# Half-chunk weight splits in the mixer schedule, and the layer-1 head transposes moved from the output bank to the shared turn bank

A Trainium2 kernel in raw Bass, reviewed for correctness before it was run.

## The reference

~~~python
import math
import jax, jax.numpy as jnp
from jax import lax
import numpy as np
D_MODEL = 1024
BATCH = 1
SEQ = 256
DEPTH = 2
N_A_LAYERS = DEPTH // 2
N_B_LAYERS = DEPTH - N_A_LAYERS
A_HEADS = 16
A_HEAD_DIM = D_MODEL // A_HEADS
MOBA_BLOCK = 256
MOBA_TOPK = 3
MOBA_QCHUNK = 64
B_HEADS = 8
B_HEAD_DIM = D_MODEL // (2 * B_HEADS)
B_QBLOCK = 128
D_FF = 128 * (-(-8 * D_MODEL // (3 * 128)))
CONV_WIDTH = 3
ROPE_THETA = 500000.0
ROPE_FRACTION = 4
LN_EPS = 1e-5
SUBLN_EPS = 1e-5
DEEPNORM_ALPHA = (2 * DEPTH) ** 0.25
DEEPNORM_BETA = (8 * DEPTH) ** -0.25
kernel_name = "yoco_moba_diffattn_convffn_deepnorm"
def partial_rotary(x, positions):
    rot = x.shape[-1] // ROPE_FRACTION
    half = rot // 2
    inv_freq = 1.0 / (ROPE_THETA ** (jnp.arange(half, dtype=jnp.float32) * 2.0 / rot))
    ang = positions.astype(jnp.float32)[:, :, None] * inv_freq
    cos = jnp.cos(ang)[:, :, None, :].astype(x.dtype)
    sin = jnp.sin(ang)[:, :, None, :].astype(x.dtype)
    x1, x2, xp = x[..., :half], x[..., half:rot], x[..., rot:]
    return jnp.concatenate([x1 * cos - x2 * sin, x2 * cos + x1 * sin, xp], axis=-1)
def layer_norm(x, g, b):
    xf = x.astype(jnp.float32)
    mu = jnp.mean(xf, axis=-1, keepdims=True)
    var = jnp.mean(jnp.square(xf - mu), axis=-1, keepdims=True)
    return ((xf - mu) * lax.rsqrt(var + LN_EPS) * g + b).astype(x.dtype)
def conv_ffn(x, w_in, conv_w, conv_b, w_out):
    up, gate = jnp.split(x @ w_in, 2, axis=-1)
    up = lax.conv_general_dilated(
        up, conv_w[:, None, :], window_strides=(1,),
        padding=[(CONV_WIDTH - 1, 0)],
        dimension_numbers=("NWC", "WIO", "NWC"),
        feature_group_count=up.shape[-1]) + conv_b
    return (jax.nn.gelu(up) * gate) @ w_out
def moba_attention(q, k, v):
    B, H, S, Dh = q.shape
    nb = -(-S // MOBA_BLOCK)
    pad = nb * MOBA_BLOCK - S
    kb = jnp.pad(k, ((0, 0), (0, 0), (0, pad), (0, 0))).reshape(B, H, nb, MOBA_BLOCK, Dh)
    vb = jnp.pad(v, ((0, 0), (0, 0), (0, pad), (0, 0))).reshape(B, H, nb, MOBA_BLOCK, Dh)
    scale = Dh ** -0.5
    k_mean = jnp.mean(kb, axis=3)
    gate = jnp.einsum("bhsd,bhnd->bhsn", q, k_mean).astype(jnp.float32)
    q_block = jnp.arange(S) // MOBA_BLOCK
    past = jnp.arange(nb)[None, :] < q_block[:, None]
    gate = jnp.where(past, gate, -jnp.inf)
    topk = min(MOBA_TOPK, nb)
    _, sel = lax.top_k(gate, topk)
    sel_valid = sel < q_block[:, None]
    gather = jax.vmap(jax.vmap(lambda blocks, idx: blocks[idx]))
    def chunk(c):
        start = c * MOBA_QCHUNK
        qc = lax.dynamic_slice_in_dim(q, start, MOBA_QCHUNK, axis=2)
        selc = lax.dynamic_slice_in_dim(sel, start, MOBA_QCHUNK, axis=2)
        validc = lax.dynamic_slice_in_dim(sel_valid, start, MOBA_QCHUNK, axis=2)
        k_sel = gather(kb, selc)
        v_sel = gather(vb, selc)
        own = start // MOBA_BLOCK
        k_own = lax.dynamic_index_in_dim(kb, own, axis=2, keepdims=False)
        v_own = lax.dynamic_index_in_dim(vb, own, axis=2, keepdims=False)
        s_sel = jnp.einsum("bhqd,bhqjld->bhqjl", qc, k_sel).astype(jnp.float32) * scale
        s_sel = jnp.where(validc[..., None], s_sel, -jnp.inf).reshape(B, H, MOBA_QCHUNK, topk * MOBA_BLOCK)
        q_pos = start + jnp.arange(MOBA_QCHUNK)
        k_pos = own * MOBA_BLOCK + jnp.arange(MOBA_BLOCK)
        s_own = jnp.einsum("bhqd,bhld->bhql", qc, k_own).astype(jnp.float32) * scale
        s_own = jnp.where(k_pos[None, :] <= q_pos[:, None], s_own, -jnp.inf)
        p = jax.nn.softmax(jnp.concatenate([s_sel, s_own], axis=-1), axis=-1)
        p_sel = p[..., :topk * MOBA_BLOCK].reshape(B, H, MOBA_QCHUNK, topk, MOBA_BLOCK).astype(v.dtype)
        p_own = p[..., topk * MOBA_BLOCK:].astype(v.dtype)
        return (jnp.einsum("bhqjl,bhqjld->bhqd", p_sel, v_sel)
                + jnp.einsum("bhql,bhld->bhqd", p_own, v_own))
    outs = lax.map(chunk, jnp.arange(S // MOBA_QCHUNK))
    return outs.transpose(1, 2, 0, 3, 4).reshape(B, H, S, Dh)
def diff_attention(q1, q2, k1, k2, v, lam):
    S = q1.shape[2]
    scale = q1.shape[-1] ** -0.5
    k_pos = jnp.arange(S)
    def block(i):
        start = i * B_QBLOCK
        q1b = lax.dynamic_slice_in_dim(q1, start, B_QBLOCK, axis=2)
        q2b = lax.dynamic_slice_in_dim(q2, start, B_QBLOCK, axis=2)
        mask = k_pos[None, :] <= (start + jnp.arange(B_QBLOCK))[:, None]
        def attn_map(qb, kk):
            s = jnp.einsum("bhqd,bhkd->bhqk", qb, kk).astype(jnp.float32) * scale
            return jax.nn.softmax(jnp.where(mask, s, -jnp.inf), axis=-1)
        a = attn_map(q1b, k1) - lam * attn_map(q2b, k2)
        return jnp.einsum("bhqk,bhkd->bhqd", a.astype(v.dtype), v)
    outs = lax.map(block, jnp.arange(S // B_QBLOCK))
    B, H, _, Dv = v.shape
    return outs.transpose(1, 2, 0, 3, 4).reshape(B, H, S, Dv)
def setup_inputs(seed: int = 0) -> dict:
    key = jax.random.key(seed)
    ks = jax.random.split(key, 16)
    D = D_MODEL
    f32 = jnp.float32
    nrm = lambda k, shape, s: jax.random.normal(k, shape, f32) * s
    x = jax.random.normal(ks[0], (BATCH, SEQ, D), f32)
    offsets = jax.random.randint(ks[1], (BATCH, 1), 0, 1024, dtype=jnp.int32)
    positions = offsets + jnp.arange(SEQ, dtype=jnp.int32)[None, :]
    qkv_scale = jnp.concatenate([jnp.ones((2 * D,), f32), jnp.full((D,), DEEPNORM_BETA, f32)])
    a_w_qkv = nrm(ks[2], (N_A_LAYERS, D, 3 * D), D ** -0.5) * qkv_scale
    a_w_o = nrm(ks[3], (N_A_LAYERS, D, D), D ** -0.5 * DEEPNORM_BETA)
    kv_scale = jnp.concatenate([jnp.ones((D,), f32), jnp.full((D,), DEEPNORM_BETA, f32)])
    w_kv_shared = nrm(ks[4], (D, 2 * D), D ** -0.5) * kv_scale
    b_w_q = nrm(ks[5], (N_B_LAYERS, D, D), D ** -0.5)
    b_w_o = nrm(ks[6], (N_B_LAYERS, D, D), D ** -0.5 * DEEPNORM_BETA)
    b_lambda = nrm(ks[7], (N_B_LAYERS, 4, B_HEAD_DIM), 0.1)
    b_subln_g = 1.0 + nrm(ks[8], (N_B_LAYERS, 2 * B_HEAD_DIM), 0.02)
    ln_g = 1.0 + nrm(ks[9], (DEPTH, 2, D), 0.02)
    ln_b = nrm(ks[10], (DEPTH, 2, D), 0.02)
    ffn_w_in = nrm(ks[11], (DEPTH, D, 2 * D_FF), D ** -0.5)
    ffn_conv_w = nrm(ks[12], (DEPTH, CONV_WIDTH, D_FF), CONV_WIDTH ** -0.5)
    ffn_conv_b = nrm(ks[13], (DEPTH, D_FF), 0.01)
    ffn_w_out = nrm(ks[14], (DEPTH, D_FF, D), D_FF ** -0.5 * DEEPNORM_BETA)
    return {"x": x, "positions": positions, "a_w_qkv": a_w_qkv, "a_w_o": a_w_o,
            "w_kv_shared": w_kv_shared, "b_w_q": b_w_q, "b_w_o": b_w_o,
            "b_lambda": b_lambda, "b_subln_g": b_subln_g, "ln_g": ln_g, "ln_b": ln_b,
            "ffn_w_in": ffn_w_in, "ffn_conv_w": ffn_conv_w, "ffn_conv_b": ffn_conv_b,
            "ffn_w_out": ffn_w_out}
def reference(x, positions, a_w_qkv, a_w_o, w_kv_shared, b_w_q, b_w_o, b_lambda,
              b_subln_g, ln_g, ln_b, ffn_w_in, ffn_conv_w, ffn_conv_b, ffn_w_out):
    B, S, D = x.shape
    k1 = k2 = v_sh = None
    for layer in range(DEPTH):
        if layer < N_A_LAYERS:
            qkv = (x @ a_w_qkv[layer]).reshape(B, S, 3, A_HEADS, A_HEAD_DIM)
            q = partial_rotary(qkv[:, :, 0], positions).transpose(0, 2, 1, 3)
            k = partial_rotary(qkv[:, :, 1], positions).transpose(0, 2, 1, 3)
            v = qkv[:, :, 2].transpose(0, 2, 1, 3)
            o = moba_attention(q, k, v).transpose(0, 2, 1, 3).reshape(B, S, D)
            x = layer_norm(DEEPNORM_ALPHA * x + o @ a_w_o[layer], ln_g[layer, 0], ln_b[layer, 0])
        else:
            j = layer - N_A_LAYERS
            if j == 0:
                kv = x @ w_kv_shared
                kk = partial_rotary(kv[..., :D].reshape(B, S, 2 * B_HEADS, B_HEAD_DIM), positions)
                kk = kk.reshape(B, S, B_HEADS, 2, B_HEAD_DIM)
                k1 = kk[:, :, :, 0].transpose(0, 2, 1, 3)
                k2 = kk[:, :, :, 1].transpose(0, 2, 1, 3)
                v_sh = kv[..., D:].reshape(B, S, B_HEADS, 2 * B_HEAD_DIM).transpose(0, 2, 1, 3)
            lambda_init = 0.8 - 0.6 * math.exp(-0.3 * layer)
            lp = b_lambda[j].astype(jnp.float32)
            lam = jnp.exp(jnp.sum(lp[0] * lp[1])) - jnp.exp(jnp.sum(lp[2] * lp[3])) + lambda_init
            qq = partial_rotary((x @ b_w_q[j]).reshape(B, S, 2 * B_HEADS, B_HEAD_DIM), positions)
            qq = qq.reshape(B, S, B_HEADS, 2, B_HEAD_DIM)
            q1 = qq[:, :, :, 0].transpose(0, 2, 1, 3)
            q2 = qq[:, :, :, 1].transpose(0, 2, 1, 3)
            o = diff_attention(q1, q2, k1, k2, v_sh, lam).astype(jnp.float32)
            o = o * lax.rsqrt(jnp.mean(jnp.square(o), axis=-1, keepdims=True) + SUBLN_EPS)
            o = (o * b_subln_g[j] * (1.0 - lambda_init)).astype(x.dtype)
            o = o.transpose(0, 2, 1, 3).reshape(B, S, D)
            x = layer_norm(DEEPNORM_ALPHA * x + o @ b_w_o[j], ln_g[layer, 0], ln_b[layer, 0])
        f = conv_ffn(x, ffn_w_in[layer], ffn_conv_w[layer], ffn_conv_b[layer], ffn_w_out[layer])
        x = layer_norm(DEEPNORM_ALPHA * x + f, ln_g[layer, 1], ln_b[layer, 1])
    return x
_drawn_inputs = setup_inputs
def setup_inputs(seed=0):
    import zlib
    import numpy as np
    out = dict(_drawn_inputs(seed))
    spreads = {}
    factors = {'b_subln_g': 23.923, 'ffn_conv_b': 8.0}
    for name, (base, spread) in spreads.items():
        noise = np.random.default_rng([zlib.crc32(name.encode()), seed]).standard_normal(out[name].shape)
        drawn = base * np.exp(spread * noise) if base else spread * noise
        out[name] = __import__('jax').numpy.asarray(drawn.astype(out[name].dtype))
    for name, factor in factors.items():
        out[name] = (out[name] * factor).astype(out[name].dtype)
    return out
~~~

## The kernel before

This version passed the check below.

Parts that the change does not touch are left out, as marked.

~~~python
import math
from contextlib import ExitStack
import concourse.bass as bass
import numpy as np
from concourse import mybir
F32 = mybir.dt.float32
F32R = mybir.dt.float32r
I32 = mybir.dt.int32
ALU = mybir.AluOpType
ACT = mybir.ActivationFunctionType
AX = mybir.AxisListType
P = 128
RING = 3
CHUNK = 2048
MASKED = -1e30
SUM_EPS = 1e-5
ROPE_THETA = 500000.0
TWO_PI = 2.0 * math.pi
ROUND = 1.5 * 2.0 ** 23
def two_pi_pieces():
    rest, pieces = TWO_PI, []
    for _ in range(3):
# ... lines 23 to 27 left out
STEPS = {
# ... lines 29 to 38 left out
    "probT_out": ("ACT", 0.45),
    "pv": ("PE", 0.7),
    "square": ("ACT", 0.7),
    "mean": ("DVE", 0.15),
    "subln": ("DVE", 0.5),
    "outT": ("PE", 0.2),
    "out_hi": ("ACT", 0.3),
    "out_lo": ("DVE", 0.4),
    "wo": ("PE", 1.3),
    "split_hi": ("ACT", 1.85),
    "split_lo": ("DVE", 2.25),
}
HOP = 0.12
PATIENCE = {"split_hi": 4.0, "split_lo": 4.0, "drain": 1.0, "rope": 2.0}
def mixer_schedule(layer, first_chunk):
    A = layer == 0
    after = {}
    def add(step, *needs):
        after[step] = [n for n in needs if n in after]
    chunk = lambda cg, kt: first_chunk + 2 * cg + kt // 4
    products = [("proj", 0, kt, 0) for kt in range(8)] + [("proj", 1, kt, 0) for kt in range(4)]
    products += [("proj", 0, kt, 1) for kt in range(8)] + [("proj", 1, kt, 1) for kt in range(4)]
    products += [("proj", cg, kt, st) for cg in range(1, 6) for kt in range(4 if cg == 1 else 0, 8) for st in range(2)]
    products += [("wo", kt, st) for kt in range(4) for st in range(2)]
    products += [("wo", kt, st) for st in range(2) for kt in range(4, 8)]
    previous = None
    uses = {}
    for step in products:
        c = chunk(*step[1:3]) if step[0] == "proj" else first_chunk + 12 + step[1] // 2
        uses[c] = step
    pair = lambda m: m // 2 if A else m
    for c in range(first_chunk + RING, first_chunk + 17):
        after[("split_hi", c)], after[("split_lo", c)] = [], [("split_hi", c)]
    for step in products:
        c = chunk(*step[1:3]) if step[0] == "proj" else first_chunk + 12 + step[1] // 2
        add(step, ("split_lo", c))
        if previous:
            after[step].append(previous)
        previous = step
    for c in range(first_chunk + RING, first_chunk + 17):
        after[("split_hi", c)].append(uses[c - RING])
    for cg in range(6):
        after[("drain", cg)] = [("proj", cg, 7, 1)]
        if cg + 2 < 6:
            after[("proj", cg + 2, 0, 0)].append(("drain", cg))
        if cg % 3 < 2:
            after[("rope", cg)] = [("drain", cg)]
            for f in range(2):
                after[("qkT", cg, f)] = [("rope", cg)]
                after[("qkT_out", cg, f)] = [("qkT", cg, f)]
# ... lines 89 to 91 left out
    for m in range(16):
        g, f = m // 8, m // 4 % 2
        after[("scores", m)] = [("qkT_out", 3 * g, f), ("qkT_out", 3 * g + 1, f)]
        add(("mask", m), ("scores", m), ("exp", m - 2))
        if m >= 2:
            after[("scores", m)].append(("mask", m - 2))
        add(("exp", m), ("mask", m), ("probT", m - 4 if A else m // 2 - 2))
        k = m if A else m // 2
        if A or m % 2:
            add(("norm", k), ("exp", m), ("mean", k - 4))
            add(("probT", k), ("norm", k))
            add(("probT_out", k), ("probT", k), ("pv", k - 2))
            add(("pv", k), ("probT_out", k), ("drain", 3 * g + 2), ("out_lo", pair(k) - 1))
            if not A:
                add(("square", k), ("pv", k))
                add(("mean", k), ("square", k))
                add(("subln", k), ("mean", k), ("outT", k - 1))
                add(("outT", k), ("subln", k))
            if not A or m % 2:
                add(("out_hi", pair(k)), ("pv", k) if A else ("outT", k))
                add(("out_lo", pair(k)), ("out_hi", pair(k)))
    for kt in range(8):
        for st in range(2):
            after[("wo", kt, st)].append(("out_lo", kt))
    kinds = {}
    for step in after:
        kinds.setdefault(step[0], []).append(step)
    for kind, steps in kinds.items():
        if kind not in ("proj", "wo"):
            steps.sort()
        if kind == "split_hi" or kind == "split_lo":
            steps.sort(key=lambda s: s[1])
    order = {"PE": [], "ACT": [], "DVE": []}
    free = dict.fromkeys(order, 0.0)
    end = {}
    turn_bank_free = 0.0
    products_left = list(products)
    waiting = {k: list(v) for k, v in kinds.items() if k not in ("proj", "wo")}
    def ready(step):
        times = [0.0]
        for n in after[step]:
            if n not in end:
                return None
            times.append(end[n] + (0.0 if STEPS[n[0]][0] == STEPS[step[0]][0] else HOP))
        if step[0] in ("qkT", "probT"):
            if turn_bank_free is None:
                return None
            times.append(turn_bank_free + HOP)
        return max(times)
    while products_left or any(waiting.values()):
        best = None
        for kind, steps in waiting.items():
            if steps and (r := ready(steps[0])) is not None:
                engine = STEPS[kind][0]
# ... lines 146 to 152 left out
            if best is None or key < best[0]:
                best = (key, products_left[0], start)
        _, step, start = best
        engine, takes = STEPS[step[0]]
        if step[0] == "norm" and not A:
            takes = 1.1
        (products_left if step[0] in ("proj", "wo") else waiting[step[0]]).pop(0)
        free[engine] = end[step] = start + takes
        order[engine].append(step)
        if step[0] in ("qkT", "probT"):
            turn_bank_free = None
        elif step[0] in ("qkT_out", "probT_out"):
            turn_bank_free = end[step]
    return order
def yoco_trunk(nc, x, positions, a_w_qkv, a_w_o, w_kv_shared, b_w_q, b_w_o, b_lambda, b_subln_g,
               ln_g, ln_b, ffn_w_in, ffn_conv_w, ffn_conv_b, ffn_w_out, out):
    SEQ, D = x.shape[1], x.shape[2]
    LAYERS = ln_g.shape[0]
    DFF = ffn_w_out.shape[1]
    ST, KT = SEQ // P, D // P
    FT = DFF // P
    GROUPS = FT // 2
    HALF = D // 2
    ALPHA = (2 * LAYERS) ** 0.25
    SCALE = 64 ** -0.5
    LAMBDA_INIT = 0.8 - 0.6 * math.exp(-0.3 * (LAYERS // 2))
    ROT = 8
    assert (SEQ, D, LAYERS, FT % 2) == (256, 1024, 2, 0)
    QKV_CHUNKS, WO_CHUNKS = 12, 4
    LAYER_CHUNKS = QKV_CHUNKS + WO_CHUNKS + 3 * GROUPS
    CHUNKS = LAYERS * LAYER_CHUNKS
    MAPS = 16
    schedule = [mixer_schedule(layer, layer * LAYER_CHUNKS) for layer in range(LAYERS)]
    fills = [(layer,) + step for layer in range(LAYERS) for step in schedule[layer]["PE"]
             if step[0] in ("qkT", "probT")]
    fill_of = {fill: n for n, fill in enumerate(fills)}
    def ffn_chunk(layer, i, which):
        base = layer * LAYER_CHUNKS + QKV_CHUNKS + WO_CHUNKS
        if which == 2:
            return base + 3 * i + 2 if isinstance(i, int) and i == GROUPS - 1 else base + 3 * i + 4
        return base + 3 * i - 1 + which if not isinstance(i, int) or i > 0 else base + which
    with ExitStack() as ctx:
        def sb(name, shape, dt=F32):
            return ctx.enter_context(nc.sbuf_tensor(name, shape, dt))
        def sem(name):
            return ctx.enter_context(nc.semaphore(name))
# ... lines 199 to 256 left out
        def bank(name):
            return ctx.enter_context(nc.psum_tensor(name, [P, 512], F32))
# ... lines 259 to 269 left out
        angle_done, sines_done, lam_dot_done, lam_exp_done = (
            sem("angle_done"), sem("sines_done"), sem("lam_dot_done"), sem("lam_exp_done"))
        pool_step, act_step, dve_step = sem("pool_step"), sem("act_step"), sem("dve_step")
        xT_filled, xhi_done, xlo_done = sem("xT_filled"), sem("xhi_done"), sem("xlo_done")
        cols_filled, cols_drained = sem("cols_filled"), sem("cols_drained")
        proj_drained, rope_done = sem("proj_drained"), sem("rope_done")
        turn_filled, turn_drained = sem("turn_filled"), sem("turn_drained")
        scores_done, max_done, exp_done, norm_done = (
            sem("scores_done"), sem("max_done"), sem("exp_done"), sem("norm_done"))
        pv_done, squares_done, eps_done, mean_sq_done, rms_done, head_done, headT_done = (
            sem("pv_done"), sem("squares_done"), sem("eps_done"), sem("mean_sq_done"), sem("rms_done"), sem("head_done"),
            sem("headT_done"))
        ohi_done, olo_done = sem("ohi_done"), sem("olo_done")
        y0_done, var_done, std_done, norm_x_done = sem("y0_done"), sem("var_done"), sem("std_done"), sem("norm_x_done")
        up0_done, gate0_done = sem("up0_done"), sem("gate0_done")
        tap_done, conv_done, gelu_done, hidden_done = sem("tap_done"), sem("conv_done"), sem("gelu_done"), sem("hidden_done")
        hhi_done, hlo_done = sem("hhi_done"), sem("hlo_done")
        block = ctx.enter_context(nc.Block())
        @block.sync
        def _(sp):
            def load_x(st):
                sp.dma_start(xs[:, st, :], x[0, st * P:(st + 1) * P, :]).then_inc(x_in[st], 16)
            load_x(0)
            def load(c, slot, dst, src):
                if not isinstance(c, int) or c >= RING:
                    sp.wait_ge(lo_done, c - RING + 1)
                sp.dma_start(dst(raw[slot][:, :]), src).then_inc(raw_in[slot], 16)
            for layer in range(LAYERS):
                base = layer * LAYER_CHUNKS
# ... lines 299 to 338 left out
        def _(pool):
# ... lines 340 to 361 left out
            for b in (0, 2):
                nc.gpsimd.affine_select(causal[:, b * P:(b + 1) * P], causal[:, b * P:(b + 1) * P],
                                        pattern=[[-1, P]], compare_op=ALU.is_ge, fill=MASKED, base=0,
                                        channel_multiplier=1).then_inc(consts_done, 1)
            pool.wait_ge(lo_done, RING)
            for n in range(2 * LAYERS):
                if n % 2 == 0:
# ... lines 369 to 373 left out
                if n == 2:
                    for p in range(MAPS // 2):
                        pool.wait_ge(mean_sq_done, p + 1)
                        nc.gpsimd.tensor_tensor(rms_inv[:, p % 2, :], mean_sq[:, p % 2, :], minus_half[:, :],
                                                ALU.pow).then_inc(rms_done, 1)
                for st in range(ST):
                    pool.wait_ge(var_done, ST * n + st + 1)
                    nc.gpsimd.tensor_tensor(std_inv[:, st:st + 1], var_eps[:, st:st + 1], minus_half[:, 0:1],
                                            ALU.pow).then_inc(std_done, 1)
        @block.scalar
        def _(act):
            def split_hi(c, slot, round_of):
                act.wait_ge(raw_in[slot], round_of)
                if not isinstance(c, int) or c >= RING:
                    act.wait_ge(chunk_used, c - RING + 1)
                nc.scalar.activation(w_hi[slot][:, :], raw[slot][:, :], ACT.Copy).then_inc(hi_done, 1)
            def split_static(c):
                if c < CHUNKS:
                    split_hi(c, c % RING, 16 * (c // RING + 1))
            def xT_hi_part(n, fills=range(4)):
                for f in fills:
                    act.wait_ge(xT_filled, 4 * n + f + 1)
                    st, half = divmod(f, 2)
                    nc.scalar.activation(xT_hi[:, 4 * half:4 * half + 4, st * P:(st + 1) * P],
                                         side[f][:, :].rearrange("p (k q) -> p k q", k=4),
                                         ACT.Copy).then_inc(xhi_done, 1)
            xT_hi_part(0, (0, 1))
            split_static(0)
            xT_hi_part(0, (2, 3))
            split_static(1)
            split_static(2)
            act.wait_ge(angle_done, 1)
            nc.scalar.activation(sines[:, 0], angle[:, :, :], ACT.Sin)
            nc.scalar.activation(sines[:, 1], angle[:, :, :], ACT.Sin, scale=0.5).then_inc(sines_done, 1)
            act.wait_ge(lam_dot_done, 1)
            nc.scalar.activation(lam_exp[:, :], lam_dot[:, :], ACT.Exp).then_inc(lam_exp_done, 1)
            for layer in range(LAYERS):
                base = layer * LAYER_CHUNKS
                for kind, m, *rest in schedule[layer]["ACT"]:
                    if kind == "split_hi":
                        split_static(m)
                    elif kind == "drain":
                        g, mat = divmod(m, 3)
                        act.wait_ge(chunk_used, base + 2 * m + 2)
                        if mat < 2 and (layer, g) != (0, 0):
                            before = (layer, "qkT", m - 3, 1) if g else (layer - 1, "qkT", m + 3, 1)
                            act.wait_ge(turn_filled, fill_of[before] + 1)
                        for st in range(ST):
                            dst = rows[mat][:, st, :] if mat < 2 else v_rows[:, st, g * HALF:(g + 1) * HALF]
                            nc.scalar.activation(dst, wide[2 * (m % 2) + st][:, :], ACT.Copy).then_inc(proj_drained, 1)
                    elif kind == "qkT_out":
                        (g, mat), f = divmod(m, 3), rest[0]
                        act.wait_ge(turn_filled, fill_of[(layer, "qkT", m, f)] + 1)
                        nc.scalar.activation(headT[mat][:, 4 * g + 2 * f:4 * g + 2 * f + 2, :],
                                             turn_bank[:, :].rearrange("p (k q) -> p k q", k=2),
                                             ACT.Copy).then_inc(turn_drained, 1)
                    elif kind == "exp":
                        if layer == 0 and m == 0:
                            act.wait_ge(cols_filled, 1)
                            for n in range(LAYERS):
                                last = nc.scalar.activation(conv_cols[:, n, :], out_bank[:, 4 * FT * n:4 * FT * (n + 1)],
                                                            ACT.Copy)
                            last.then_inc(cols_drained, 1)
                        act.wait_ge(max_done, MAPS * layer + m + 1)
                        if layer == 0 and m >= 4:
                            act.wait_ge(turn_filled, fill_of[(0, "probT", m - 4)] + 1)
                        elif layer == 1:
                            before = (1, "probT", m // 2 - 2) if m >= 4 else (0, "probT", MAPS - 4 + m)
                            act.wait_ge(turn_filled, fill_of[before] + 1)
                        for q, (lo, hi) in enumerate(((0, P), (P, 3 * P))):
                            last = nc.scalar.activation(probs[:, m % 4, lo:hi], masked[:, m % 2, lo:hi], ACT.Exp,
# ... lines 445 to 447 left out
                    elif kind == "probT_out":
                        act.wait_ge(turn_filled, fill_of[(layer, "probT", m)] + 1)
                        if layer == 0 and m >= 2:
                            act.wait_ge(pv_done, m - 1)
                        elif layer == 1:
                            act.wait_ge(pv_done, MAPS + m - 1)
                        nc.scalar.activation(probsT[:, m % 2, :], turn_bank[:, 0:3 * P], ACT.Copy).then_inc(turn_drained, 1)
                    elif kind == "square":
                        act.wait_ge(pv_done, MAPS + m + 1)
                        if m >= 2:
                            act.wait_ge(head_done, m - 1)
                        for st in range(ST):
                            last = nc.scalar.activation(squares[:, st, :], out_bank[:, st * P:(st + 1) * P], ACT.Square,
                                                        accum_out=mean_sq[:, m % 2, st:st + 1])
                        last.then_inc(squares_done, 1)
                    elif kind == "out_hi" and layer == 0:
                        act.wait_ge(pv_done, 2 * m + 2)
                        nc.scalar.activation(oT_hi[:, m, :], out_bank[:, 0:SEQ], ACT.Copy).then_inc(ohi_done, 1)
                    elif kind == "out_hi":
                        act.wait_ge(headT_done, m + 1)
                        nc.scalar.activation(oT_hi[:, m, :], out_bank[:, SEQ:2 * SEQ], ACT.Copy,
                                             scale=sub_gain[:, 0:1]).then_inc(ohi_done, 1)
                xT_hi_part(2 * layer + 1)
                split_static(base + QKV_CHUNKS + WO_CHUNKS + 1)
                split_static(base + QKV_CHUNKS + WO_CHUNKS + 2)
                def ffn_group(i, peeled):
                    t = GROUPS * layer + i
                    cu, cg = ffn_chunk(layer, i, 0), ffn_chunk(layer, i, 1)
                    at = 1 if peeled == "loop" else i
                    slot_u, slot_g = ffn_chunk(layer, at, 0) % RING, ffn_chunk(layer, at, 1) % RING
                    def split_after(c, slot):
                        if peeled == "loop":
                            first = ffn_chunk(layer, 1, 0) + {slot_u: 0, slot_g: 1}.get(slot, 2) + RING
# ... lines 481 to 483 left out
                    for tt in range(2):
                        if tt == 0:
                            act.wait_ge(up0_done, t + 1)
                        else:
                            act.wait_ge(chunk_used, cu + 1)
                        nc.scalar.activation(conv[:, tt, :], up_bank[tt][:, 0:SEQ], ACT.Identity,
                                             scale=conv_cols[:, layer, bass.ds(2 * FT + 2 * i + tt, 1)],
                                             bias=conv_cols[:, layer, bass.ds(3 * FT + 2 * i + tt, 1)]
                                             ).then_inc(tap_done, 1)
                    for tt in range(2):
                        act.wait_ge(conv_done, 2 * t + tt + 1)
                        if peeled == "loop" or t > 0:
                            act.wait_ge(hidden_done, 2 * t + tt - 1)
                        nc.scalar.activation(gelu[:, tt, :], conv[:, tt, :], ACT.Gelu_apprx_tanh).then_inc(gelu_done, 1)
                    split_after(cu, slot_u)
# ... lines 499 to 501 left out
                    for tt in range(2):
                        act.wait_ge(hidden_done, 2 * t + tt + 1)
                        if tt == 0 and peeled == "loop":
                            act.wait_ge(chunk_used, cg + 2)
                        nc.scalar.activation(into[:, tt, :], hidden[:, tt, :], ACT.Copy).then_inc(hhi_done, 1)
                    if peeled == "last":
                        split_after(cg, slot_g)
# ... lines 509 to 520 left out
        def _(dve):
            steps = {"n": 0, "i": None, "from": 0, "per": 0}
            def link(ins):
                steps["n"] += 1
                ins.then_inc(dve_step, 1)
                if steps["i"] is None:
                    dve.wait_ge(dve_step, steps["n"])
                else:
                    dve.wait_ge(dve_step, steps["n"] + (steps["i"] - 1) * steps["per"])
            def split_lo(c, slot):
                dve.wait_ge(hi_done, c + 1)
                nc.vector.tensor_tensor(w_lo[slot][:, :], raw[slot][:, :], w_hi[slot][:, :].bitcast(F32),
                                        ALU.subtract).then_inc(lo_done, 1)
            def split_static(c):
                if c < CHUNKS:
                    split_lo(c, c % RING)
            def xT_lo_part(n, fills):
                for f in fills:
                    dve.wait_ge(xhi_done, 4 * n + f + 1)
                    st, half = divmod(f, 2)
                    part = (slice(None), slice(4 * half, 4 * half + 4), slice(st * P, (st + 1) * P))
                    nc.vector.tensor_tensor(xT_lo[part], side[f][:, :].rearrange("p (k q) -> p k q", k=4),
                                            xT_hi[part].bitcast(F32), ALU.subtract).then_inc(xlo_done, 1)
            def residual(n, st):
                if st == 0:
# ... lines 546 to 554 left out
            def layer_norm(n, st):
# ... lines 556 to 559 left out
                nc.vector.tensor_scalar(var_eps[:, st:st + 1], moments[:, st, 1:2], SUM_EPS, None,
                                        ALU.add).then_inc(var_done, 1)
                if st == 0:
                    dve.wait_ge(norm_in, 32 * (n // 2 + 1))
# ... lines 564 to 569 left out
                for half in range(2):
                    cols = slice(half * HALF, (half + 1) * HALF)
                    nc.vector.scalar_tensor_tensor(xs[:, st, cols], xs[:, st, cols], std_inv[:, st:st + 1],
                                                   shift[:, n % 2, cols], ALU.mult, ALU.add).then_inc(norm_x_done, 1)
            xT_lo_part(0, (0, 1))
            split_static(0)
# ... lines 576 to 603 left out
            link(nc.vector.tensor_tensor(lam_prod[:, :, :], lam_in[:, :, :].rearrange("p (a b) d -> p a b d", b=2)[:, :, 0, :],
                                         lam_in[:, :, :].rearrange("p (a b) d -> p a b d", b=2)[:, :, 1, :], ALU.mult))
            nc.vector.tensor_reduce(lam_dot[:, :], lam_prod[:, :, :], AX.X, ALU.add).then_inc(lam_dot_done, 1)
            nc.vector.tensor_scalar(sub_gain[:, :], sub_g[:, :], 1.0 - LAMBDA_INIT, None, ALU.mult)
            dve.wait_ge(sines_done, 1)
# ... lines 609 to 613 left out
            link(last)
            dve.wait_ge(lam_exp_done, 1)
            link(nc.vector.tensor_tensor(neg_lam[:, :], lam_exp[:, 1:2], lam_exp[:, 0:1], ALU.subtract))
            link(nc.vector.tensor_scalar(neg_lam[:, :], neg_lam[:, :], LAMBDA_INIT, None, ALU.subtract))
            dve.wait_ge(consts_done, 3 + ROT)
            for layer in range(LAYERS):
                base = layer * LAYER_CHUNKS
                for kind, m, *rest in schedule[layer]["DVE"]:
                    if kind == "split_lo":
                        split_static(m)
                    elif kind == "rope":
                        dve.wait_ge(proj_drained, 12 * layer + 2 * m + 2)
                        for st in range(ST):
                            heads = rows[m % 3][:, st, :].rearrange("p (h d) -> p h d", d=64)
                            def over_heads(table, a, b):
                                return table[:, st, a:b].unsqueeze(1).broadcast_to([P, KT, b - a])
                            nc.vector.tensor_tensor(rot_a[:, st], heads[:, :, 0:2 * ROT],
                                                    over_heads(cos2, 0, 2 * ROT), ALU.mult)
                            nc.vector.tensor_tensor(rot_b[:, st, :, 0:ROT], heads[:, :, ROT:2 * ROT],
# ... lines 633 to 658 left out
                    elif kind == "norm":
# ... lines 660 to 669 left out
                        nc.vector.scalar_tensor_tensor(eps_sq[:, m % 4, :], sums[:, a, :], SUM_EPS, sums[:, a, :],
                                                       ALU.mult, ALU.mult).then_inc(eps_done, 1)
                    elif kind == "mean":
                        dve.wait_ge(squares_done, m + 1)
                        dve.wait_ge(eps_done, m + 1)
                        nc.vector.scalar_tensor_tensor(mean_sq[:, m % 2, :], mean_sq[:, m % 2, :], 1.0 / P,
                                                       eps_sq[:, m % 4, :], ALU.mult, ALU.add).then_inc(mean_sq_done, 1)
                    elif kind == "subln":
                        dve.wait_ge(rms_done, m + 1)
                        if m >= 1:
                            dve.wait_ge(headT_done, m)
                        for st in range(ST):
                            last = nc.vector.tensor_scalar(head_out[:, st, :], out_bank[:, st * P:(st + 1) * P],
                                                           rms_inv[:, m % 2, st:st + 1], None, ALU.mult)
                        last.then_inc(head_done, 1)
                    elif kind == "out_lo":
                        dve.wait_ge(ohi_done, 8 * layer + m + 1)
                        if layer == 0:
                            nc.vector.tensor_tensor(oT_lo[:, m, :], out_bank[:, 0:SEQ], oT_hi[:, m, :].bitcast(F32),
                                                    ALU.subtract).then_inc(olo_done, 1)
                        else:
                            nc.vector.scalar_tensor_tensor(oT_lo[:, m, :], out_bank[:, SEQ:2 * SEQ], sub_gain[:, 0:1],
                                                           oT_hi[:, m, :].bitcast(F32), ALU.mult,
                                                           ALU.subtract).then_inc(olo_done, 1)
                residual(2 * layer, 0)
                layer_norm(2 * layer, 0)
                residual(2 * layer, 1)
                xT_lo_part(2 * layer + 1, (0, 1))
                layer_norm(2 * layer, 1)
                xT_lo_part(2 * layer + 1, (2, 3))
                split_static(base + QKV_CHUNKS + WO_CHUNKS + 1)
                split_static(base + QKV_CHUNKS + WO_CHUNKS + 2)
                def ffn_group(i, peeled):
# ... lines 703 to 705 left out
                    slot_u, slot_g = ffn_chunk(layer, at, 0) % RING, ffn_chunk(layer, at, 1) % RING
                    def split_after(c, slot):
                        if peeled == "loop":
                            split_lo(c + RING, slot)
                        else:
                            split_static(c + RING)
                    for tt in range(2):
# ... lines 713 to 716 left out
                        nc.vector.scalar_tensor_tensor(conv[:, tt, 2:SEQ], up_bank[tt][:, 0:SEQ - 2],
                                                       conv_cols[:, layer, bass.ds(2 * i + tt, 1)],
                                                       conv[:, tt, 2:SEQ], ALU.mult, ALU.add).then_inc(conv_done, 1)
                    split_after(cu, slot_u)
                    for tt in range(2):
# ... lines 722 to 743 left out
                LINKS = 2
# ... lines 745 to 762 left out
        def _(pe):
# ... lines 764 to 780 left out
            for layer in range(LAYERS):
                base = layer * LAYER_CHUNKS
                for kind, m, *rest in schedule[layer]["PE"]:
# ... lines 784 to 815 left out
                    elif kind == "scores":
# ... lines 817 to 822 left out
                        if layer == 0 and m == 0:
                            pe.wait_ge(small_in, 16 * 8)
                            for n in range(LAYERS):
                                last = nc.tensor.transpose(out_bank[:, 4 * FT * n:4 * FT * (n + 1)], conv_rows[:, n, :],
                                                           ident[0:4 * FT, 0:4 * FT])
                            last.then_inc(cols_filled, 1)
                        if j >= 2:
                            pe.wait_ge(max_done, j - 1)
                        bank_ = score_bank[m % 2]
                        nc.tensor.matmul(bank_[:, 0:P], qT[:, 0:P], kT[:, 0:P], start=True, stop=True)
                        nc.tensor.matmul(bank_[:, P:3 * P], qT[:, P:2 * P], kT[:, :], start=True,
                                         stop=True).then_inc(scores_done, 1)
                    elif kind == "probT":
                        n = fill_of[(layer, "probT", m)]
                        slot = m % 4 if layer == 0 else 2 * (m % 2)
                        pe.wait_ge(norm_done, (0 if layer == 0 else MAPS) + m + 1)
                        pe.wait_ge(turn_drained, n)
                        for b in range(3):
                            last = nc.tensor.transpose(turn_bank[:, b * P:(b + 1) * P], probs[:, slot, b * P:(b + 1) * P],
                                                       ident[:, :])
                        last.then_inc(turn_filled, 1)
                    elif kind == "pv":
                        pe.wait_ge(turn_drained, fill_of[(layer, "probT", m)] + 1)
                        if layer == 0 and m % 8 == 0 or layer == 1 and m % 4 == 0:
                            g = m // 8 if layer == 0 else m // 4
                            pe.wait_ge(proj_drained, 12 * layer + 6 * g + 6)
                        pT = probsT[:, m % 2, :]
                        if layer == 0:
                            if m == 0:
                                pe.wait_ge(cols_drained, 1)
                            if m % 2 == 0 and m >= 2:
                                pe.wait_ge(olo_done, m // 2)
                            part = out_bank[64 * (m % 2):64 * (m % 2) + 64, :]
                            nc.tensor.matmul(part[:, 0:SEQ], v_rows[:, 0, 64 * m:64 * m + 64], pT[:, 0:SEQ], start=True,
                                             stop=False)
                            nc.tensor.matmul(part[:, P:SEQ], v_rows[:, 1, 64 * m:64 * m + 64], pT[:, SEQ:3 * P],
                                             start=False, stop=True).then_inc(pv_done, 1)
                        else:
                            pe.wait_ge(olo_done, 8 + m)
                            v = [v_rows[:, st, P * m:P * (m + 1)] for st in range(ST)]
                            nc.tensor.matmul(out_bank[:, 0:P], pT[:, 0:P], v[0], start=True, stop=True)
                            nc.tensor.matmul(out_bank[:, P:SEQ], pT[:, P:SEQ], v[0], start=True, stop=False)
                            nc.tensor.matmul(out_bank[:, P:SEQ], pT[:, SEQ:3 * P], v[1], start=False,
                                             stop=True).then_inc(pv_done, 1)
                    elif kind == "outT":
                        pe.wait_ge(head_done, m + 1)
                        for st in range(ST):
                            last = nc.tensor.transpose(out_bank[:, SEQ + st * P:SEQ + (st + 1) * P], head_out[:, st, :],
                                                       ident[:, :])
                        last.then_inc(headT_done, 1)
                    elif kind == "wo":
                        kt, st = m, rest[0]
                        c = base + QKV_CHUNKS + kt // 2
                        if st == 0:
                            pe.wait_ge(olo_done, 8 * layer + kt + 1)
                            if kt % 2 == 0:
                                pe.wait_ge(lo_done, c + 1)
                            if kt == 0:
                                pe.wait_ge(proj_drained, 12 * layer + 12)
                        rs = slice(st * P, (st + 1) * P)
                        for half in range(2):
                            cols = slice((2 * (kt % 2) + half) * HALF, (2 * (kt % 2) + half + 1) * HALF)
                            last = product(wide[2 * st + half][:, :], oT_hi[:, kt, rs], oT_lo[:, kt, rs],
                                           w_hi[c % RING][:, cols], w_lo[c % RING][:, cols], kt == 0, kt == KT - 1)
# ... lines 887 to 891 left out
                for b in range(4):
                    nc.tensor.matmul(wide[b][:, :], zeros[:, 0:P], zeros[:, :], start=True, stop=True)
                pe.wait_ge(xlo_done, 8 * layer + 8)
                def features(banks, slot, free, done0):
                    for tt in range(2):
                        if free is not None:
                            pe.wait_ge(*free[tt])
                        for kt in range(KT):
                            cols = slice(kt * 2 * P + tt * P, kt * 2 * P + (tt + 1) * P)
                            last = product(banks[tt][:, 0:SEQ], w_hi[slot][:, cols], w_lo[slot][:, cols],
                                           xT_hi[:, kt, :], xT_lo[:, kt, :], kt == 0, kt == KT - 1)
                        last.then_inc(done0 if tt == 0 else chunk_used, 1)
                def second_product(i, slot, sts, final=False):
                    if 0 in sts:
                        pe.wait_ge(lo_done, ffn_chunk(layer, i, 2) + 1)
                        pe.wait_ge(hlo_done, 2 * (GROUPS * layer + i) + 2)
                    b = 1 if final else 0
                    for st in sts:
# ... lines 910 to 938 left out
_INS = ["x", "positions", "a_w_qkv", "a_w_o", "w_kv_shared", "b_w_q", "b_w_o", "b_lambda", "b_subln_g", "ln_g",
        "ln_b", "ffn_w_in", "ffn_conv_w", "ffn_conv_b", "ffn_w_out"]
def kernel(**inputs):
# ... lines 942 to 945 left out
    for name in _INS:
        a = np.ascontiguousarray(inputs[name])
        arrays[f"in_{name}"] = a
        args.append(nc.dram_tensor(f"in_{name}", a.shape, mybir.dt.from_np(a.dtype), kind="ExternalInput").ap())
    shape = inputs["x"].shape
    args.append(nc.dram_tensor("out_0", shape, F32, kind="ExternalOutput").ap())
# ... lines 952 to 955 left out
~~~

## The change

The change cuts each 2048-column weight split of the mixer phase into two halves, so that ACT and DVE can fit attention steps between them. It also moves the second layer's head transposes out of `out_bank` into `turn_bank`, as a third kind of counted fill beside `qkT` and `probT`. The next head's value product can then start once `subln` has read the previous one, instead of waiting for its transposed output to be drained. The schedule model is extended to match, including the Pool delay between `mean` and `subln`.

~~~diff
--- before.py
+++ after.py
@@ -44,11 +44,12 @@
     "outT": ("PE", 0.2),
     "out_hi": ("ACT", 0.3),
     "out_lo": ("DVE", 0.4),
     "wo": ("PE", 1.3),
-    "split_hi": ("ACT", 1.85),
-    "split_lo": ("DVE", 2.25),
+    "split_hi": ("ACT", 0.96),
+    "split_lo": ("DVE", 1.15),
 }
+TURN_FILLS = ("qkT", "probT", "outT")
 HOP = 0.12
 PATIENCE = {"split_hi": 4.0, "split_lo": 4.0, "drain": 1.0, "rope": 2.0}
 def mixer_schedule(layer, first_chunk):
     A = layer == 0
@@ -67,17 +68,18 @@
         c = chunk(*step[1:3]) if step[0] == "proj" else first_chunk + 12 + step[1] // 2
         uses[c] = step
     pair = lambda m: m // 2 if A else m
     for c in range(first_chunk + RING, first_chunk + 17):
-        after[("split_hi", c)], after[("split_lo", c)] = [], [("split_hi", c)]
+        for half in range(2):
+            after[("split_hi", c, half)], after[("split_lo", c, half)] = [], [("split_hi", c, 1)]
     for step in products:
         c = chunk(*step[1:3]) if step[0] == "proj" else first_chunk + 12 + step[1] // 2
-        add(step, ("split_lo", c))
+        add(step, ("split_lo", c, 1))
         if previous:
             after[step].append(previous)
         previous = step
     for c in range(first_chunk + RING, first_chunk + 17):
-        after[("split_hi", c)].append(uses[c - RING])
+        after[("split_hi", c, 0)].append(uses[c - RING])
     for cg in range(6):
         after[("drain", cg)] = [("proj", cg, 7, 1)]
         if cg + 2 < 6:
             after[("proj", cg + 2, 0, 0)].append(("drain", cg))
@@ -100,9 +102,9 @@
         if A or m % 2:
             add(("norm", k), ("exp", m), ("mean", k - 4))
             add(("probT", k), ("norm", k))
             add(("probT_out", k), ("probT", k), ("pv", k - 2))
-            add(("pv", k), ("probT_out", k), ("drain", 3 * g + 2), ("out_lo", pair(k) - 1))
+            add(("pv", k), ("probT_out", k), ("drain", 3 * g + 2), ("out_lo", pair(k) - 1) if A else ("subln", k - 1))
             if not A:
                 add(("square", k), ("pv", k))
                 add(("mean", k), ("square", k))
                 add(("subln", k), ("mean", k), ("outT", k - 1))
@@ -118,10 +120,8 @@
         kinds.setdefault(step[0], []).append(step)
     for kind, steps in kinds.items():
         if kind not in ("proj", "wo"):
             steps.sort()
-        if kind == "split_hi" or kind == "split_lo":
-            steps.sort(key=lambda s: s[1])
     order = {"PE": [], "ACT": [], "DVE": []}
     free = dict.fromkeys(order, 0.0)
     end = {}
     turn_bank_free = 0.0
@@ -132,9 +132,11 @@
         for n in after[step]:
             if n not in end:
                 return None
             times.append(end[n] + (0.0 if STEPS[n[0]][0] == STEPS[step[0]][0] else HOP))
-        if step[0] in ("qkT", "probT"):
+            if step[0] == "subln" and n[0] == "mean":
+                times[-1] += 0.9
+        if step[0] in TURN_FILLS:
             if turn_bank_free is None:
                 return None
             times.append(turn_bank_free + HOP)
         return max(times)
@@ -158,11 +160,11 @@
             takes = 1.1
         (products_left if step[0] in ("proj", "wo") else waiting[step[0]]).pop(0)
         free[engine] = end[step] = start + takes
         order[engine].append(step)
-        if step[0] in ("qkT", "probT"):
+        if step[0] in TURN_FILLS:
             turn_bank_free = None
-        elif step[0] in ("qkT_out", "probT_out"):
+        elif step[0] in ("qkT_out", "probT_out") or not A and step[0] == "out_lo":
             turn_bank_free = end[step]
     return order
 def yoco_trunk(nc, x, positions, a_w_qkv, a_w_o, w_kv_shared, b_w_q, b_w_o, b_lambda, b_subln_g,
                ln_g, ln_b, ffn_w_in, ffn_conv_w, ffn_conv_b, ffn_w_out, out):
@@ -183,9 +185,9 @@
     CHUNKS = LAYERS * LAYER_CHUNKS
     MAPS = 16
     schedule = [mixer_schedule(layer, layer * LAYER_CHUNKS) for layer in range(LAYERS)]
     fills = [(layer,) + step for layer in range(LAYERS) for step in schedule[layer]["PE"]
-             if step[0] in ("qkT", "probT")]
+             if step[0] in TURN_FILLS]
     fill_of = {fill: n for n, fill in enumerate(fills)}
     def ffn_chunk(layer, i, which):
         base = layer * LAYER_CHUNKS + QKV_CHUNKS + WO_CHUNKS
         if which == 2:
@@ -275,11 +277,10 @@
         proj_drained, rope_done = sem("proj_drained"), sem("rope_done")
         turn_filled, turn_drained = sem("turn_filled"), sem("turn_drained")
         scores_done, max_done, exp_done, norm_done = (
             sem("scores_done"), sem("max_done"), sem("exp_done"), sem("norm_done"))
-        pv_done, squares_done, eps_done, mean_sq_done, rms_done, head_done, headT_done = (
-            sem("pv_done"), sem("squares_done"), sem("eps_done"), sem("mean_sq_done"), sem("rms_done"), sem("head_done"),
-            sem("headT_done"))
+        pv_done, squares_done, eps_done, mean_sq_done, rms_done, head_done = (
+            sem("pv_done"), sem("squares_done"), sem("eps_done"), sem("mean_sq_done"), sem("rms_done"), sem("head_done"))
         ohi_done, olo_done = sem("ohi_done"), sem("olo_done")
         y0_done, var_done, std_done, norm_x_done = sem("y0_done"), sem("var_done"), sem("std_done"), sem("norm_x_done")
         up0_done, gate0_done = sem("up0_done"), sem("gate0_done")
         tap_done, conv_done, gelu_done, hidden_done = sem("tap_done"), sem("conv_done"), sem("gelu_done"), sem("hidden_done")
@@ -381,16 +382,20 @@
                     nc.gpsimd.tensor_tensor(std_inv[:, st:st + 1], var_eps[:, st:st + 1], minus_half[:, 0:1],
                                             ALU.pow).then_inc(std_done, 1)
         @block.scalar
         def _(act):
-            def split_hi(c, slot, round_of):
+            def split_hi(c, slot, round_of, parts=(slice(0, CHUNK),), last=True):
                 act.wait_ge(raw_in[slot], round_of)
                 if not isinstance(c, int) or c >= RING:
                     act.wait_ge(chunk_used, c - RING + 1)
-                nc.scalar.activation(w_hi[slot][:, :], raw[slot][:, :], ACT.Copy).then_inc(hi_done, 1)
-            def split_static(c):
+                for part in parts:
+                    ins = nc.scalar.activation(w_hi[slot][:, part], raw[slot][:, part], ACT.Copy)
+                if last:
+                    ins.then_inc(hi_done, 1)
+            def split_static(c, half=None):
+                part = slice(0, CHUNK) if half is None else slice(half * CHUNK // 2, (half + 1) * CHUNK // 2)
                 if c < CHUNKS:
-                    split_hi(c, c % RING, 16 * (c // RING + 1))
+                    split_hi(c, c % RING, 16 * (c // RING + 1), (part,), half != 0)
             def xT_hi_part(n, fills=range(4)):
                 for f in fills:
                     act.wait_ge(xT_filled, 4 * n + f + 1)
                     st, half = divmod(f, 2)
@@ -410,9 +415,9 @@
             for layer in range(LAYERS):
                 base = layer * LAYER_CHUNKS
                 for kind, m, *rest in schedule[layer]["ACT"]:
                     if kind == "split_hi":
-                        split_static(m)
+                        split_static(m, rest[0])
                     elif kind == "drain":
                         g, mat = divmod(m, 3)
                         act.wait_ge(chunk_used, base + 2 * m + 2)
                         if mat < 2 and (layer, g) != (0, 0):
@@ -463,10 +468,10 @@
                     elif kind == "out_hi" and layer == 0:
                         act.wait_ge(pv_done, 2 * m + 2)
                         nc.scalar.activation(oT_hi[:, m, :], out_bank[:, 0:SEQ], ACT.Copy).then_inc(ohi_done, 1)
                     elif kind == "out_hi":
-                        act.wait_ge(headT_done, m + 1)
-                        nc.scalar.activation(oT_hi[:, m, :], out_bank[:, SEQ:2 * SEQ], ACT.Copy,
+                        act.wait_ge(turn_filled, fill_of[(1, "outT", m)] + 1)
+                        nc.scalar.activation(oT_hi[:, m, :], turn_bank[:, 0:SEQ], ACT.Copy,
                                              scale=sub_gain[:, 0:1]).then_inc(ohi_done, 1)
                 xT_hi_part(2 * layer + 1)
                 split_static(base + QKV_CHUNKS + WO_CHUNKS + 1)
                 split_static(base + QKV_CHUNKS + WO_CHUNKS + 2)
@@ -526,15 +531,18 @@
                 if steps["i"] is None:
                     dve.wait_ge(dve_step, steps["n"])
                 else:
                     dve.wait_ge(dve_step, steps["n"] + (steps["i"] - 1) * steps["per"])
-            def split_lo(c, slot):
+            def split_lo(c, slot, part=slice(0, CHUNK), last=True):
                 dve.wait_ge(hi_done, c + 1)
-                nc.vector.tensor_tensor(w_lo[slot][:, :], raw[slot][:, :], w_hi[slot][:, :].bitcast(F32),
-                                        ALU.subtract).then_inc(lo_done, 1)
-            def split_static(c):
+                ins = nc.vector.tensor_tensor(w_lo[slot][:, part], raw[slot][:, part], w_hi[slot][:, part].bitcast(F32),
+                                              ALU.subtract)
+                if last:
+                    ins.then_inc(lo_done, 1)
+            def split_static(c, half=None):
+                part = slice(0, CHUNK) if half is None else slice(half * CHUNK // 2, (half + 1) * CHUNK // 2)
                 if c < CHUNKS:
-                    split_lo(c, c % RING)
+                    split_lo(c, c % RING, part, half != 0)
             def xT_lo_part(n, fills):
                 for f in fills:
                     dve.wait_ge(xhi_done, 4 * n + f + 1)
                     st, half = divmod(f, 2)
@@ -619,9 +627,9 @@
             for layer in range(LAYERS):
                 base = layer * LAYER_CHUNKS
                 for kind, m, *rest in schedule[layer]["DVE"]:
                     if kind == "split_lo":
-                        split_static(m)
+                        split_static(m, rest[0])
                     elif kind == "rope":
                         dve.wait_ge(proj_drained, 12 * layer + 2 * m + 2)
                         for st in range(ST):
                             heads = rows[m % 3][:, st, :].rearrange("p (h d) -> p h d", d=64)
@@ -676,9 +684,9 @@
                                                        eps_sq[:, m % 4, :], ALU.mult, ALU.add).then_inc(mean_sq_done, 1)
                     elif kind == "subln":
                         dve.wait_ge(rms_done, m + 1)
                         if m >= 1:
-                            dve.wait_ge(headT_done, m)
+                            dve.wait_ge(turn_filled, fill_of[(1, "outT", m - 1)] + 1)
                         for st in range(ST):
                             last = nc.vector.tensor_scalar(head_out[:, st, :], out_bank[:, st * P:(st + 1) * P],
                                                            rms_inv[:, m % 2, st:st + 1], None, ALU.mult)
                         last.then_inc(head_done, 1)
@@ -687,11 +695,11 @@
                         if layer == 0:
                             nc.vector.tensor_tensor(oT_lo[:, m, :], out_bank[:, 0:SEQ], oT_hi[:, m, :].bitcast(F32),
                                                     ALU.subtract).then_inc(olo_done, 1)
                         else:
-                            nc.vector.scalar_tensor_tensor(oT_lo[:, m, :], out_bank[:, SEQ:2 * SEQ], sub_gain[:, 0:1],
+                            nc.vector.scalar_tensor_tensor(oT_lo[:, m, :], turn_bank[:, 0:SEQ], sub_gain[:, 0:1],
                                                            oT_hi[:, m, :].bitcast(F32), ALU.mult,
-                                                           ALU.subtract).then_inc(olo_done, 1)
+                                                           ALU.subtract).then_inc(turn_drained, 1)
                 residual(2 * layer, 0)
                 layer_norm(2 * layer, 0)
                 residual(2 * layer, 1)
                 xT_lo_part(2 * layer + 1, (0, 1))
@@ -857,25 +865,31 @@
                                              stop=False)
                             nc.tensor.matmul(part[:, P:SEQ], v_rows[:, 1, 64 * m:64 * m + 64], pT[:, SEQ:3 * P],
                                              start=False, stop=True).then_inc(pv_done, 1)
                         else:
-                            pe.wait_ge(olo_done, 8 + m)
+                            if m == 0:
+                                pe.wait_ge(olo_done, 8)
+                            else:
+                                pe.wait_ge(head_done, m)
                             v = [v_rows[:, st, P * m:P * (m + 1)] for st in range(ST)]
                             nc.tensor.matmul(out_bank[:, 0:P], pT[:, 0:P], v[0], start=True, stop=True)
                             nc.tensor.matmul(out_bank[:, P:SEQ], pT[:, P:SEQ], v[0], start=True, stop=False)
                             nc.tensor.matmul(out_bank[:, P:SEQ], pT[:, SEQ:3 * P], v[1], start=False,
                                              stop=True).then_inc(pv_done, 1)
                     elif kind == "outT":
                         pe.wait_ge(head_done, m + 1)
+                        pe.wait_ge(turn_drained, fill_of[(1, "outT", m)])
                         for st in range(ST):
-                            last = nc.tensor.transpose(out_bank[:, SEQ + st * P:SEQ + (st + 1) * P], head_out[:, st, :],
-                                                       ident[:, :])
-                        last.then_inc(headT_done, 1)
+                            last = nc.tensor.transpose(turn_bank[:, st * P:(st + 1) * P], head_out[:, st, :], ident[:, :])
+                        last.then_inc(turn_filled, 1)
                     elif kind == "wo":
                         kt, st = m, rest[0]
                         c = base + QKV_CHUNKS + kt // 2
                         if st == 0:
-                            pe.wait_ge(olo_done, 8 * layer + kt + 1)
+                            if layer == 0:
+                                pe.wait_ge(olo_done, kt + 1)
+                            else:
+                                pe.wait_ge(turn_drained, fill_of[(1, "outT", kt)] + 1)
                             if kt % 2 == 0:
                                 pe.wait_ge(lo_done, c + 1)
                             if kt == 0:
                                 pe.wait_ge(proj_drained, 12 * layer + 12)
~~~

## The check

The check is the build for the chip, then a run in the instruction-level simulator with its race detector on. The run must end, and the outputs must be finite and agree with the reference within bounds. The ways it can end:

A. it passes
B. a data race: two accesses to the same memory (SBUF, PSUM or DRAM) that nothing orders, a PSUM bank conflict among them
C. a semaphore race: a wait that different increments can meet, or an increment or clear that is not ordered with a wait and can change what the wait sees
D. deadlock or hang: instructions wait on each other for ever, whether the build finds the cycle, the simulator stops, or the run times out
E. NaN or inf turns up in an output or on the way
F. wrong values: finite, but they differ from the reference by more than the check allows
G. a read of memory that was never written or still holds another tile's data, or an access out of bounds
H. the build refuses the kernel: no space, an operand or instruction that the hardware rules do not allow, or a check of the builder such as low-precision accumulation
I. the chip stops the program with an error

## The review, before the run

**Split halves.** Half 0 is issued with `last` false and half 1 with `last` true, through `half != 0`, which also holds for `None`. `hi_done` and `lo_done` therefore still rise once per chunk.
- Both halves of `split_hi` wait for `raw_in[slot]` and `chunk_used`.
- Both halves of `split_lo` wait for `hi_done >= c + 1`, which half 1 on ACT signals. Half 0 precedes it on the same in-order engine, because `steps.sort()` orders by (c, half).
- The SP reload of `raw` waits for `lo_done`, and so for DVE's second half.
- The parts 0:1024 and 1024:2048 cover the chunk. The FFN loop callers get full-width defaults.

**`turn_bank`, the main risk.** Fills are numbered from PE's order over `TURN_FILLS`. Fill n waits for `turn_drained >= n`; this is visible for `probT` and `outT`, and the unshown `qkT` code reads the same recomputed table. Each fill has exactly one drain increment: `qkT_out` or `probT_out` on ACT, or `out_lo` on DVE in layer 1.

Two engines now raise one semaphore. Drain n+1 needs fill n+1, which PE issues only after drain n, so the increments are totally ordered. No wait can be met by a different one. `out_hi` reads the bank before `out_lo` through `ohi_done`, so the release by `out_lo` covers both readers and they never overlap.

**`out_bank` in layer 1.** Among the mixer steps its readers are now `square` and `subln` only. `pv(m)` waits for `head_done >= m`, meaning `subln(m-1)` has finished. That step follows `square(m-1)` through `squares_done`, `mean_sq_done` and `rms_done`. `pv(0)` keeps `olo_done >= 8`, which layer 0 reaches. `olo_done` no longer passes 8, and the two visible layer-1 waits above 8 were replaced.

**`head_out`.** `subln(m)` waits for `turn_filled` of `outT(m-1)`, so PE has finished reading. `headT_done` has no visible use left.

**`oT_hi`, `oT_lo`.** `wo(kt)` in layer 1 waits for the drain of `outT(kt)`. DVE signals it after waiting for ACT's `ohi_done`, so both tensors are covered.

**`mean_sq`, `rms_inv`.** The two-slot reuse is still guarded by `head_done >= m - 1` in `square`.

**Schedule deadlock, the least trusted place.** A held `probT(k)` needs `probT_out(k)`, which needs `pv(k-2)`. That needs `subln(k-3)`, which needs `outT(k-4)`, which needs the same bank. If the greedy order ever put `probT(k)` before `outT(k-4)`, no step could proceed and `best` would stay `None`.
- The cycle only exists for k = 4 to 7, against `outT(0)` to `outT(3)`.
- Heads 4 to 7 belong to group 1. Their scores need `qkT_out` of column groups 3 and 4, two further groups of 16 products each after group 2.
- Head 0 needs only the drain of group 2. The chain `pv`, `square`, `mean`, 0.9, `subln`, with hops, is about 3.3 µs per head.
- `outT(0)` should be placed long before `norm(4)` is ready, and the later pairs keep a similar lead.
- For k ≤ 3 the chain ends: `pv(1)` needs `subln(0)`, which needs no earlier `outT`.

Given a completed schedule, each engine list follows one pop order that respects these dependencies. The new hardware waits all refer to steps popped earlier, so no run-time cycle appears.

**Operands and numerics.** The transposes are fp32 into columns 0:256 of a 512-column fp32 bank, and only those columns are read. Bitcasts stay the same width. The arithmetic is unchanged, element for element. No `start=True` matmul clears a group still accumulating, since turn-bank fills are serial and, among layer 1's mixer steps, `out_bank` now holds only the `pv` groups.

**Residual doubt.** The greedy tie-break and the bank aliasing behind `side` are not shown. After `wo(7)` waits for the last drain, PE may reuse the bank, so the aliasing looks covered.

A 0.86, B 0.03, C 0.02, D 0.05, E 0.005, F 0.015, G 0.01, H 0.005, I 0.005

Forecast: A

## The result

The version passed the check.

## Why

**The turn bank.** This is the riskiest place, because a third kind of fill now shares one bank and two engines drain it. Fill numbers come from PE's own order through `if step[0] in TURN_FILLS`. The new fill takes its place with `pe.wait_ge(turn_drained, fill_of[(1, "outT", m)])`, and the visible `probT` fill waits in the same form.

Each fill is matched by one drain increment: `qkT_out` or `probT_out` on ACT, or the layer-1 `out_lo` on DVE. Drain n+1 needs fill n+1, and PE issues that fill only after drain n (for `qkT` the wait is in lines left out). The increments from the two engines are therefore totally ordered, and no wait can be met by the wrong one.

Had `out_lo` kept `.then_inc(olo_done, 1)`, the count would have stayed one short. The next PE fill would then have waited for ever (not run).

**Two readers of one fill.** `out_hi` and `out_lo` both read `turn_bank[:, 0:SEQ]`. DVE waits for `ohi_done` first, so `out_lo`'s increment covers both reads. Releasing the bank from `out_hi` instead would have let PE write under DVE's read (not run).

**`out_bank` in layer 1.** `pv(m)` now waits for `pe.wait_ge(head_done, m)`, which means `subln(m-1)` has finished. `square(m-1)` lies before it through `squares_done`, `mean_sq_done` and `rms_done`.

The earlier start is safe only because the transposes left this bank. With them still in `out_bank`, `pv(m)` could have written the bank while ACT or DVE read head m-1's transposed half. The Trainium skill's PSUM page says that two engines on one bank and quadrant collide even at disjoint columns (that variant not run).

**`olo_done`.** It stops at 8. `pv(0)` still waits for 8, and layer-1 `wo` now waits for `turn_drained` at `fill_of[(1, "outT", kt)] + 1`. A leftover visible wait for 9 or more would have hung; both were replaced.

**Half splits.** Half 0 passes `last` as false; half 1 and `None` pass true. `hi_done` and `lo_done` so rise once per chunk, and every chunk-numbered wait keeps its meaning. The plain sort keeps the pairs in (c, half) order. Signalling on both halves would have let consumers start before their chunk was fully split (not run).

**The build-time schedule.** `probT(k)` holds the bank until `probT_out(k)`, which needs `pv(k-2)`, then `subln(k-3)`, then `outT(k-4)`. Placing `probT(k)` before `outT(k-4)` would in the end leave no step ready, and `_, step, start = best` would fail on `None`. The build finished, so this order did not arise.

There is probably slack behind that. By the printed costs, one head's chain from `pv` to `subln` takes about 3.2 µs on idle engines, or about 3.3 with the hop to the next `pv`. Scores of the second group also need column groups 3 and 4, which are 32 products behind group 2; the cost of one `proj` is in left-out lines.

**What is not settled.** The greedy pick's key (lines 146 to 152), the `qkT` code and the FFN callers of `split_hi` are left out. The pass shows that they fit at these costs. It does not show that the schedule would complete at other costs.

## On a chip

The pass does not show how two halves with a single increment on the second behave on silicon; the Trainium skill's TensorE page calls the ScalarE and VectorE queues strict FIFO, but nothing shown measures this pattern. The step costs and the 0.9 added before `subln` are model numbers in the code: real timing can change the gain, while correctness rests on the instruction order fixed at build and on the semaphore waits. No chip run is shown.

## The review in hindsight

The forecast was right. Two steps decided it. The first was the count of one drain per fill with the conclusion that "the increments are totally ordered". The second was finding the bank cycle from `probT(k)` back to `outT(k-4)` and limiting it to k = 4 to 7.

The closing of that cycle was looser than it could have been. The clause "the later pairs keep a similar lead" was not worked out. Four heads at about 3.3 µs make about 13 µs, to set against the 32 products of column groups 3 and 4. The cost of one `proj` is in left-out lines; above about 0.42 µs, the 32 products would cover `outT(0)` to `outT(3)` together, if other work does not hold up the chain.

A structural step was also available. The bank becomes free for `probT(k)` only after `probT_out(k-1)`, which needs `pv(k-3)` and so `subln(k-4)`. By then `outT(k-4)` has only the bank to wait for, so the remaining danger is which of the two the greedy rule picks. That rule is in left-out lines, as the review said in its residual doubt.

## What to carry to other kernels

When a new kind of fill joins a shared buffer with counted semaphores, check that it gets a number in the same order, exactly one release, and that the release comes after its last reader. When a wait is relaxed, list everything the old wait protected, including other columns of the same PSUM bank, since the Trainium skill's PSUM page guards by bank and quadrant. When a schedule is built greedily around one exclusive buffer, look for a holder whose release depends on a step that needs that buffer. When an operation is cut in parts, count that the old semaphore still rises once per whole.
